# A change to a kernel

A Trainium2 kernel in raw Bass. Each change is traced through the code before it is run; then its result is given, and at the end why.

## The inputs

From the reference program:

~~~python
D_MODEL = 1024
BATCH = 1
SEQ = 256
DEPTH = 2
NORM_EPS = 1e-6
GLA_HEADS = 4
GLA_DV = D_MODEL // 8
GLA_DK = GLA_DV // 2
GLA_LOWRANK = 16
GLA_TAU = 16.0
GLA_CHUNK = 64
NSA_HEADS = 8
NSA_KV_GROUPS = 2
NSA_HEAD_DIM = D_MODEL // 16
CMP_BLOCK = 32
CMP_STRIDE = 16
CMP_HIDDEN = 4 * NSA_HEAD_DIM
SEL_BLOCK = 64
N_SELECT = 8
WINDOW = 512
Q_BLOCK = 128
D_INNER = 2 * D_MODEL
SSM_HEAD_DIM = 64
SSM_HEADS = D_INNER // SSM_HEAD_DIM
SSM_GROUPS = 4
SSM_STATE = 128
CONV_K = 4
SSM_CHUNK = 64
CONV_CH = D_INNER + 2 * SSM_GROUPS * SSM_STATE
FFN_DENSE = ((8 * D_MODEL // 3 + 127) // 128) * 128
N_EXPERTS = 8
TOP_K = 2
FFN_EXPERT = 7 * D_MODEL // 2
N_EVEN = (DEPTH + 1) // 2
N_ODD = DEPTH // 2
HYB_SPLITS = (GLA_HEADS * GLA_DK, GLA_HEADS * GLA_DK, GLA_HEADS * GLA_DV, GLA_LOWRANK, GLA_HEADS * GLA_DV,
              NSA_HEADS * NSA_HEAD_DIM, 6 * NSA_KV_GROUPS * NSA_HEAD_DIM, 3 * NSA_HEADS)
HYB_IN = sum(HYB_SPLITS)
SSM_SPLITS = (D_INNER, CONV_CH, SSM_HEADS)
def setup_inputs(seed=0):
    out = dict(first_inputs(seed))
    for name, value in second_inputs(seed + 1).items():
        if name != "x":
            out[name + "_2"] = value
    return out
def setup_inputs(seed=0):
    import zlib
    import numpy as np
    out = dict(_drawn_inputs(seed))
    spreads = {}
    factors = {'gla_gk_bias': 5.784,
     'gla_out_norm': 2.71,
     'nsa_cmp_pe': 5.432,
     'dense_mod_b': 3.024,
     'ssm_conv_b': 5.208,
     'ssm_d': 3.36,
     'moe_mod_b': 2.785,
     'norm1_g_2': 3.643,
     'ev_conv_b_2': 8.0,
     'ev_ln_g_2': 7.684,
     'ev_ln_b_2': 8.0,
     'ev_lq1_2': 6.696,
     'ev_lk1_2': 8.0,
     'ev_lq2_2': 8.0,
     'ev_lk2_2': 8.0,
     'ev_subln_g_2': 6.443,
     'od_hy_short_b_2': 8.0,
     'od_hy_b1_2': 8.0,
     'od_hy_freq1_2': 8.0,
     'od_hy_b2_2': 8.0,
     'od_hy_freq2_2': 8.0,
     'od_dn_alog_f_2': 8.0,
     'od_dn_dtb_f_2': 6.907,
     'od_dn_dtb_b_2': 3.666,
     'od_dn_norm_g_2': 8.0}
    for name, (base, spread) in spreads.items():
        noise = np.random.default_rng([zlib.crc32(name.encode()), seed]).standard_normal(out[name].shape)
        drawn = base * np.exp(spread * noise) if base else spread * noise
        out[name] = jnp.asarray(drawn.astype(out[name].dtype))
    for name, factor in factors.items():
        out[name] = (out[name] * factor).astype(out[name].dtype)
    return out
~~~

## The kernel

This version passes the check below. Parts that the changes do not touch are left out, as marked.

~~~python
from contextlib import ExitStack
import concourse.bass as bass
from concourse import mybir
import numpy as np
F32 = mybir.dt.float32
F32R = mybir.dt.float32r
U32 = mybir.dt.uint32
I32 = mybir.dt.int32
ALU = mybir.AluOpType
ACT = mybir.ActivationFunctionType
AX = mybir.AxisListType
MUL, ADD, SUB, MAX, MIN = ALU.mult, ALU.add, ALU.subtract, ALU.max, ALU.min
# ... lines 13 to 16 left out
ARENA = 24300
# ... lines 18 to 39 left out
    at, n = {}, 0
    for name, k in table:
        at[name] = (n, k)
# ... lines 43 to 56 left out
    def __init__(self, ap, name, before):
        self.ap, self.name, self.before = ap, name, before
class Counts:
    def __init__(self, nc, ctx, banks):
        self.nc, self.ctx, self.banks = nc, ctx, banks
        self.sems, self.value, self.emptied, self.freed = {}, {}, {}, {}
        self.ends, self.bank_of, self.signaller, self.counting = {}, {}, {}, True
        self.restart()
# ... lines 65 to 70 left out
    def take(self, *name, keep=False):
        while self.turn % 8 in self.kept.values():
            self.turn += 1
        i = self.turn % 8
        self.turn += 1
        b = Bank(self.banks[i], name, self.held_by[i])
        self.held_by[i] = name
        self.bank_of[name] = self.banks[i]
        if keep:
            self.kept[name] = i
        return b
# ... lines 82 to 92 left out
    def __init__(self, g, counts, who):
        self.g, self.c, self.who = g, counts, who
        self.n, self.seen, self.mine = {}, {}, None
# ... lines 96 to 99 left out
    def wait_ge(self, *name):
        if not self.c.counting:
            self._wait(*self.c.value[name])
        return self
# ... lines 104 to 112 left out
    def done(self, *name, empties=None, frees=()):
        sem = name[0].split(".")[0] + "_" + WHO[self.who]
        self.n[sem] = self.n.get(sem, 0) + 1
        self.mine = (sem, self.n[sem])
        if self.c.counting:
            assert len(name) == 1 or name not in self.c.value, name
            assert self.c.signaller.setdefault(name[0], self.who) == self.who, name
            self.c.value[name] = self.mine
            if empties is not None:
                self.c.emptied.setdefault(empties, []).append(self.mine)
            for i in frees:
                self.c.freed.setdefault(i, []).append(self.mine)
        return self.c.sem(sem), 1
# ... lines 126 to 146 left out
class Memory:
    def __init__(self, nc, ctx, n, size=ARENA, parts=()):
        self.at, self.size = 0, size
        self.ap = ctx.enter_context(nc.sbuf_tensor(f"AR{n}", [128, size], F32))
        self.fr = [ctx.enter_context(nc.sbuf_tensor(f"FR{n}_{i}", [128, k], F32R)) for i, k in enumerate(parts)]
    def get(self, size, pat=None, **kw):
        a = self.ap[:, self.at:self.at + size]
        self.at += size
        assert self.at <= self.size, self.at
        return a.rearrange(pat, **kw) if pat else a
class Stage:
# ... lines 158 to 168 stand in the diff
            name, nt, _ = self.left[0]
            self.step(name, nt // 2, self.j)
            self.j += 1
            if self.j > nt // 2:
                self.left.pop(0)
                self.j = 0
    def finish(self, name):
        while any(m[0] == name for m in self.left):
            self.go()
class Line:
    def __init__(self, groups):
        self.groups = groups
        self.sums = [(v, 14 * v + i, t) for v, k in enumerate(groups) for i in range(14) for t in range(k)]
        self.steps = len(self.sums) // 4
        self.at, self.last_up = {}, {}
        for c, (_, n, _) in enumerate(self.sums):
            self.at.setdefault(n, c)
            self.last_up[n] = c // 4
# ... lines 187 to 203 left out
        names, at, last = [], {}, {}
# ... lines 205 to 209 left out
        for step in range(self.steps + 3):
# ... lines 211 to 222 left out
def ssm_steps(n):
# ... lines 224 to 232 stand in the diff
        order.extend([name] * n)
    def step(name, slots, j):
        if j < slots:
            load(name)
    bg = Background(step)
    bg.finish("hyb_mod")
    for u in range(9):
        load("hyb_in")
        bg.go(hybrid_steps(u))
    load("cmp_w1", 4)
# ... lines 243 to 249 stand in the diff
    bg.finish("dense_mod")
    names = []
    for n in range(12):
        names += ["dense_g", "dense_u"] * (n < 11) + ["dense_d"] * (n > 0)
    made, used = 0, 0
# ... lines 255 to 260 stand in the diff
    for n in range(12):
# ... lines 262 to 265 left out
        if n:
# ... lines 267 to 272 stand in the diff
    for i in range(8):
        load("ssm_out")
        bg.go(i >= 2)
    bg.finish("moe_mod")
    bg.finish("ada0")
    order.extend(name for name, _ in RANKED.slots()[0])
    bg.finish("ada0")
    load("ev_in", 8)
# ... lines 281 to 285 left out
    for block in range(2):
# ... lines 287 to 294 left out
        names, made, used = [], 0, 0
# ... lines 296 to 306 left out
class Places:
    def __init__(self):
        self.key, self.count, self.holds = {}, {}, {}
    def add(self, place, key):
        self.key[place] = key
    def take(self, allowed, tag, key):
        place = min(allowed, key=lambda x: (self.key[x], x))
        before = self.holds.get(place)
        self.key[place], self.holds[place] = key, tag
        self.count[place] = self.count.get(place, 0) + 1
        return place, self.count[place], before
def program(nc, W, CS, SM, XIN, OUT):
    with ExitStack() as ctx:
        def sb(name, shape, dt=F32):
            return ctx.enter_context(nc.sbuf_tensor(name, shape, dt))
# ... lines 322 to 333 left out
        HT = sb("HT", [128, 8, 512])
        SC, SC2 = sb("SC", [128, 8]), sb("SC2", [128, 8, 2 * BATCH["ada0"] + 30])
# ... lines 336 to 342 stand in the diff
        landed2 = [ctx.enter_context(nc.semaphore(f"s_landed2_{i}")) for i in range(MORE)]
# ... lines 344 to 381 left out
        def sm(name, a=0, b=None, p=(0, 128)):
            o, k = so[name]
            return sml[p[0]:p[1], o + a:o + (k if b is None else b)]
# ... lines 385 to 398 left out
        def thin(g, out, w, rhs, ready=None, first=True):
            for k in range(8):
# ... lines 401 to 403 left out
                ins = g.matmul(out[q, :], w[:, k, 0:32], rhs(k), start=first and k < 4, stop=k >= 4, skip_group_check=True)
# ... lines 405 to 419 stand in the diff
            first_mod[name_] = n_mods
            n_mods += nt_ // 2
        def mod_pe(g, s):
            bank = {}
            def step(name, slots, j):
                nt, ncond = MN[name][0].shape[1:3]
                if j == 0:
                    bank[0] = counts.take("mod", name, keep=True)
                b = bank[0]
                n = first_mod[name] + j - 1
                if j == (name not in BATCH):
                    s.wait_emptied(b)
                def turned_batch():
                    per = BATCH[name]
                    rows = ncond * per
                    s.wait_ge("mod.mac", n)
# ... lines 436 to 444 left out
                def products():
                    i, r = slot(name, j), j % BATCH[name]
                    rows, made = condition(name, r)
# ... lines 448 to 455 left out
                elif j > 0:
# ... lines 457 to 463 stand in the diff
                nt, ncond = M.shape[1], M.shape[2]
                n = first_mod[name] + j
                if j < slots and name in BATCH:
                    if j % BATCH[name] == BATCH[name] - 1:
                        s.wait_ge("mod.thin", n)
                        g.tensor_copy(mrow[:, :], counts.bank("mod", name)[:, 256:512]).then_inc(*s.done("mod.mac", n))
# ... lines 470 to 499 left out
                else:
                    g.tensor_tensor(M[:, :, 0], b[:, 0:nt], bias_of[name], ADD).then_inc(*s.done("mod", name, empties=("mod", name)))
                for i, norm in enumerate(norms_of[name]):
# ... lines 503 to 509 stand in the diff
            for k, row in enumerate(tiles):
                wait(k)
                for i, (t, q) in enumerate(row):
# ... lines 513 to 575 left out
        def norm_dve(g, s, x, dst, weight, pair=None, M=None, shift_at=0, halves=(0,), between=None, first=None):
            for h in halves:
# ... lines 578 to 585 left out
                for k in range(10):
# ... lines 587 to 589 left out
                    if k >= 2 and pair is not None:
                        j = k - 2
                        s.wait_ge("norm.h", x, j, h)
                        g.scalar_tensor_tensor(out=pair[1][:, j, c], in0=HT[:, j, c], scalar=M[:, shift_at + j, h:h + 1], in1=pair[0][:, j, c].bitcast(F32),
                                               op0=ADD, op1=SUB).then_inc(*s.done("norm.lo", x, j, h))
        def mod_weight(name, i):
            return lambda k, h: MN[name][1][:, i, k, h:h + 1]
        def norm_done(s, x, halves=(0,)):
# ... lines 598 to 611 stand in the diff
            return [counts.take(x, m, keep=True) for m in range(4)]
        def down_slot(g, s, x, name, i, n, acc, rhs, ready, load=True, free=True, kks=(0, 1)):
# ... lines 614 to 634 left out
        def down_pe(g, s, x, name, n, rhs, ready, bg=None, load=True, free=True, later=None, steps=None):
# ... lines 636 to 641 left out
        def residual_dve(g, s, x, ready, M, gate_at, c=0):
            for m in range(8):
                s.wait_ge(*(("two", x, m // 2) if m < 6 else ready))
                ps = counts.bank(x, m // 2)[:, (m % 2) * 256:(m % 2) * 256 + 256]
                g.scalar_tensor_tensor(out=XT[:, c, m, :], in0=ps, scalar=M[:, gate_at + m, c:c + 1], in1=XT[:, c, m, :], op0=MUL,
                                       op1=ADD).then_inc(*s.done("res", x, m, empties=(x, m // 2) if m % 2 else None))
        class Splits:
            def __init__(self, x, names, fr, parts, get):
                self.x, self.names, self.parts, self.get = x, names, parts, get
                self.hi = fr[0][:, :].rearrange("p (r c) -> p r c", r=parts)
                self.lo = fr[1][:, :].rearrange("p (r c) -> p r c", r=parts)
                self.made, self.used = 0, 0
            def pair(self, i):
                return self.hi[:, i % self.parts, :], self.lo[:, i % self.parts, :]
# ... lines 656 to 685 left out
            def __init__(self, x, names, hi, released, get):
                self.x, self.names, self.hi, self.released, self.get = x, names, hi, released, get
                self.made = 0
            def pair(self, i):
                return self.hi(i)[0], ring_low[:, where[slot(*self.names[i])][0], :]
# ... lines 691 to 740 left out
        hy = Stage()
        m_ = memory(1, 25900)
        with ExitStack() as first:
            hy.low = first.enter_context(nc.sbuf_tensor("hy_low", [128, 25900], F32R))
        hy.hhi, hy.hlo = HT_low[:, :, 256:512], XT_low[:, 1, :, :]
# ... lines 746 to 751 stand in the diff
        hy.gt = m_.get(48, "p (t c) -> p t c", t=2)
        hy.rT = m_.get(1024, "p (k t) -> p k t", k=4)
        hy.qB = m_.get(1024, "p (k t) -> p k t", k=4)
        hy.K2 = m_.get(1024, "p (j g t) -> p j g t", j=2, g=2)
        hy.kS = [m_.get(256) for _ in range(2)]
        hy.vS = [m_.get(256, "p (t c) -> p t c", t=2) for _ in range(2)]
        hy.oA = m_.get(1024, "p (h t) -> p h t", h=4)
        hy.oB = m_.get(1024, "p (h t) -> p h t", h=4)
        hy.dec = m_.get(8, "p (k n) -> p k n", k=2)
        hy.ktm = m_.get(512, "p (t c) -> p t c", t=2)
        hy.AT = m_.get(1024, "p (x h c) -> p x h c", x=2, h=4)
        hy.SS = m_.get(768, "p (n k v) -> p n k v", n=3, k=2)
        hy.X = m_.get(1024, "p (j m c) -> p j m c", j=2, m=16)
        hy.cS = [m_.get(256) for _ in range(2)]
        hy.hT = m_.get(64, "p (k c) -> p k c", k=2)
        hy.hV = m_.get(256, "p (q k c) -> p q k c", q=2, k=2)
        hy.kc = m_.get(15)
        hy.vcz = m_.get(512, "p (h d) -> p h d", h=8)
        sc_at = m_.at
        hy.sc = [[m_.get(1024 * (q + 1), "p (h k) -> p h k", h=8) for _ in range(2)] for q in range(2)]
        hy.scc = [m_.get(128, "p (h k) -> p h k", h=8) for _ in range(2)]
        hy.PTc = [m_.get(128) for _ in range(2)]
        hy.mx = [m_.get(24, "p (b h) -> p b h", b=3) for _ in range(2)]
        hy.su = [m_.get(24, "p (b h) -> p b h", b=3) for _ in range(2)]
        hy.PT = [m_.get(2048, "p (h x q) -> p h x q", h=8, x=2)]
        mark_ = m_.at
        hy.high_at = {HY_K: mark_ - 2048, HY_Q: sc_at + 4096, HY_V: mark_ - 2048, HY_R: mark_ - 2048, HY_R + 1: mark_}
        hy.PT.append(m_.get(2048, "p (h x q) -> p h x q", h=8, x=2))
        m_.at = mark_
        hy.la = m_.get(512, "p (k t) -> p k t", k=2)
        hy.t1 = m_.get(512, "p (k t) -> p k t", k=2)
        hy.t2 = m_.get(512, "p (k t) -> p k t", k=2)
        hy.t3 = m_.get(512, "p (k t) -> p k t", k=2)
        hy.dist = cs("dist").rearrange("p (q k) -> p q k", q=2)
# ... lines 786 to 792 stand in the diff
# ... lines 793 to 803 left out
        def hybrid_pe(g, s, bg):
# ... lines 805 to 929 left out
            for u in (HY_SLC, HY_WIN):
                keys_values(u)
# ... lines 932 to 938 stand in the diff
# ... lines 939 to 953 left out
            for x in range(2):
                for k in range(2):
                    for o in range(2):
                        ins = mm(g, b[o].ap[:, (2 * x + k) * 128:(2 * x + k) * 128 + 128],
                                 [(hy.kd[half(o), k, x * 128:x * 128 + 128], hy.qd[half(o), k, x * 128:x * 128 + 128])])
# ... lines 959 to 965 stand in the diff
            s.wait_ge("hy.ktm").wait_ge("hy.pr", HY_V).wait_ge("hy.pr", HY_V + 1)
            for n in range(3):
                b = counts.take("hy.ss", n)
                s.wait_emptied(b)
                for h in range(4):
                    ins = mm(g, b.ap[half(h % 2), (h // 2) * 128:(h // 2) * 128 + 128],
# ... lines 972 to 978 stand in the diff
# ... lines 979 to 985 left out
            for h in range(4):
                s.wait_emptied(b[h])
                for x in range(2):
                    g.matmul(b[h].ap[:, x * 128:x * 128 + 128], hy.vtm[:, x, h * 128:h * 128 + 128], hy.AT[:, x, h, :], start=x == 0, stop=False,
                             skip_group_check=True)
# ... lines 991 to 1127 left out
        def hybrid_dve(g, s, bg):
# ... lines 1129 to 1179 left out
            s.wait_ge("hy.hhi")
# ... lines 1181 to 1187 stand in the diff
            g.tensor_tensor(hy.kte, ps, hy.la, MUL).then_inc(*s.done("hy.kte"))
# ... lines 1189 to 1200 left out
            for o in range(2):
                s.wait_ge("hy.at_ps", o).wait_ge("hy.padded")
                m = bc(cs("bdc").bitcast(U32).unsqueeze(1), (128, 2, 128))
                for x in range(2):
# ... lines 1205 to 1211 stand in the diff
                for k in range(2):
# ... lines 1213 to 1215 left out
                    else:
                        s.wait_ge("hy.ss", n - 1, k)
# ... lines 1218 to 1224 stand in the diff
            g.tensor_tensor(hy.vcz, bc(ps[:, 128:192].unsqueeze(1), (128, 8, 64)), bc(cs("hm").unsqueeze(2), (128, 8, 64)), MUL).then_inc(
# ... lines 1226 to 1278 left out
        de = Stage()
        m_ = memory(2, 2400, (4 * SLOT, 4 * SLOT, 2048, 2048, 1536, 1536))
        de.fr, (de.HH, de.HL) = m_.fr[0:2], m_.fr[2:4]
        de.d = [x[:, :].rearrange("p (r k t) -> p r k t", r=3, k=2) for x in m_.fr[4:6]]
        de.hid = [m_.get(512, "p (k t) -> p k t", k=2) for _ in range(2)]
        de.sg = [m_.get(256) for _ in range(2)]
        de.names = []
        for n_ in range(12):
# ... lines 1287 to 1295 stand in the diff
            acc = [counts.take("dn.down", m, keep=True) for m in range(4)]
            for n in range(12):
                if n < 11:
                    two = [w.next(), w.next()]
                    if n == 0:
                        b = [counts.take("dn.gu", 0, h) for h in range(2)]
                        s.wait_emptied(b[0]).wait_emptied(b[1]).wait_ge("dn.lo", two[1])
                        up3_by_k(g, s, "dense", 0, hs, [
                            (w.pair(two[0]), 0, b[0].ap[:, 0:256], True, None),
                            (w.pair(two[1]), 0, b[0].ap[:, 256:512], False, lambda: s.done("dn.gu", 0, 0)),
# ... lines 1306 to 1311 stand in the diff
                        for j in range(2):
                            s.wait_ge("dn.lo", two[j])
                            ins = up3(g, w.pair(two[j]), hs, h * 128, b.ap[:, j * 256:j * 256 + 256])
                            if h and j == 0:
                                ins.then_inc(*s.done("dn.used", two[0]))
# ... lines 1317 to 1331 left out
        def dense_act(g, s):
# ... lines 1333 to 1340 left out
            for n in range(12):
                if n < 11:
                    w.act(g, s, 3)
                    w.act(g, s, 2)
                    for h in range(2):
# ... lines 1346 to 1348 left out
                        g.activation(de.sg[h], counts.bank("dn.gu", n, h)[:, 0:256], ACT.Silu).then_inc(*s.done("dn.sg", n, h))
                    s.wait_ge("dn.hid", n, 1)
                    if n >= 3:
                        s.wait_ge("dn.used", dense_at(n - 2) + 2)
                    g.activation(de.d[0][:, n % 3, :, :], de.hid[n % 2], ACT.Copy).then_inc(*s.done("dn.d_hi", n))
# ... lines 1354 to 1363 stand in the diff
                    w.dve(g, s, 2)
                    for h in range(2):
                        s.wait_ge("dn.sg", n, h)
                        if n >= 2:
                            s.wait_ge("dn.d_lo", n - 2)
                        g.tensor_tensor(de.hid[n % 2][:, h, :], de.sg[h], counts.bank("dn.gu", n, h)[:, 256:512], MUL).then_inc(
# ... lines 1370 to 1372 left out
                    s.wait_ge("dn.d_hi", n).wait_ge("dn.hid", n, 1)
                    if n >= 3:
                        s.wait_ge("dn.used", dense_at(n - 2) + 2)
                    g.tensor_tensor(de.d[1][:, n % 3, :, :], de.hid[n % 2], de.d[0][:, n % 3, :, :].bitcast(F32), SUB).then_inc(*s.done("dn.d_lo", n))
# ... lines 1377 to 1383 stand in the diff
        with ExitStack() as first:
# ... lines 1385 to 1429 left out
        def mamba_pe(g, s, bg):
# ... lines 1431 to 1509 left out
# ... lines 1510 to 1515 stand in the diff
            s.wait_emptied(b)
            wait_slot(s, i)
            thin(g, b.ap[:, 0:256], by8(i), lambda k: HT[:, k, 0:256], lambda k: s.wait_ge("norm.h", "ssm", k, 0)).then_inc(*s.done("ma.dtS_ps", frees=(i,)))
# ... lines 1519 to 1560 left out
            for i in range(8):
# ... lines 1562 to 1567 left out
                if i < 2:
                    down_slot(g, s, "ma.down", "ssm_out", i, 8, acc, lambda k: ma.y[:, k, :], [("ma.g", 2 * i + 1)])
                else:
                    down_split(i, acc)
                bg.go((0, 1, 1, 1, 1, 1, 1, 0)[i])
            down_end("ma.down")
            s.mark("ma.end")
        def mamba_act(g, s):
            table_act(g, s)
            norm_act(g, s, "ssm", lambda h, k: s.wait_ge("res", "dn.down", k))
            shift_act(g, s, "ssm", MN["ssm_mod"][0], 0)
            s.wait_marks("dn.end")
# ... lines 1580 to 1648 left out
# ... lines 1649 to 1654 stand in the diff
# ... lines 1655 to 1726 left out
            gated(1)
            rstd_dve(g, s, "ma.rms3", 13, 2)
            low(1)
            bg.go()
            gated(2)
            gated(3)
            low(2)
            low(3)
            for n in range(11, 15):
                bg.go()
                w.make_dve(g, s, n + ma.early)
            bg.go()
            residual_dve(g, s, "ma.down", ("ma.used", 13), MN["ssm_mod"][0], 16)
            s.mark("ma.end")
        mo = Stage()
        m_ = memory(4, 25900)
# ... lines 1743 to 1909 left out
            def up(b):
                sums = line.sums[4 * b:4 * b + 4]
                bank = counts.take(p + ".gu", b)
                s.wait_emptied(bank)
                for e, _, _ in sums:
                    s.wait_ge(p + ".g", e, 1)
                for j, h in enumerate(line.halves(b)):
                    name = ("moe_a", "moe_b")[h]
                    w, used_up = {}, []
                    for n in line.rounds(b):
                        at, landing, tag = weight(p, name, n)
                        w[n] = at.rearrange("p (k c) -> p k c", k=4)
                        if b == line.at[n] // 4:
                            g.wait_ge(*landing)
                        if b == line.last_up[n]:
                            used_up.append(tag)
                    for k in range(4):
                        for i, (e, n, t) in enumerate(sums):
                            ins = g.matmul(bank.ap[group(i), :], mo.hg[e % 2][:, 4 * h + k, group(t)], w[n][:, k, :], start=j == 0 and k == 0,
                                           stop=j == 1 and k == 3, skip_group_check=True)
                    ins.then_inc(*s.done(p + ".up", b, j, frees=used_up))
# ... lines 1931 to 1999 left out
            def up(b):
                s.wait_ge(p + ".up", b, 1)
                if b >= 2:
                    s.wait_ge(p + ".hu", b - 2)
                g.activation(mo.sg[b % 2], counts.bank(p + ".gu", b)[:, 0:256], ACT.Silu).then_inc(*s.done(p + ".sg", b))
# ... lines 2005 to 2025 left out
        def experts_dve(g, s, p, key, gate, load_flag=None):
# ... lines 2027 to 2031 left out
            def up(b):
                s.wait_ge(p + ".sg", b)
                if b >= 2:
                    s.wait_ge(p + ".turn", (b - 2) // 2 * 2)
                g.tensor_tensor(mo.hu[b % 2], mo.sg[b % 2], counts.bank(p + ".gu", b)[:, 256:512], MUL).then_inc(*s.done(p + ".hu", b, empties=(p + ".gu", b)))
# ... lines 2037 to 2059 left out
                    g.scalar_tensor_tensor(out=XT[:, 0, m, :], in0=ps, scalar=MN["moe_mod"][0][:, 16 + m, 0:1], in1=XT[:, 0, m, :], op0=MUL,
                                           op1=ADD).then_inc(*s.done(p + ".res", e, m, empties=(p + ".scat", e, m // 2) if m % 2 else None))
# ... lines 2062 to 2081 left out
            def __init__(self, g, s):
                self.g, self.s = g, s
            def load(self):
                self.s.wait_ge("mo.flag")
                self.v = self.g.value_load(mo.flag[0:1, 0:1], min_val=0, max_val=1)
# ... lines 2087 to 2129 left out
        m_ = memory(5, 25952)
# ... lines 2131 to 2147 left out
        m_.at = 25952 - 4096
# ... lines 2149 to 2160 left out
        def even_pe(g, s, bg):
# ... lines 2162 to 2217 left out
            def out(c, i, ready):
                down_slot(g, s, f"ev.down{c}", "ev_out", i, 4, acc[c], lambda k: (ev.C if k < 4 else ev.oD)[:, k % 4, c * 256:c * 256 + 256], ready,
                          load=c == 0, free=c == 1)
# ... lines 2221 to 2244 left out
            tokens(1)
# ... lines 2246 to 2252 stand in the diff
                    values(t - 3)
# ... lines 2254 to 2276 left out
        def even_act(g, s):
            def gate(p):
# ... lines 2279 to 2361 left out
        def even_dve(g, s, bg):
# ... lines 2363 to 2408 left out
            for t in range(17):
# ... lines 2410 to 2415 left out
                if t >= 1:
# ... lines 2417 to 2421 left out
                    s.own().tensor_tensor(ev.su[:, c + 1:c + 2], ev.su[:, c + 1:c + 2], lam[:, 3:4], MUL).then_inc(*s.done("ev.cmb", i, 1))
# ... lines 2423 to 2429 stand in the diff
                    s.own().tensor_tensor(ev.C, ev.C, bc(ev.R.unsqueeze(1), (128, 4, 512)), SUB).then_inc(*s.done("ev.cent"))
# ... lines 2431 to 2434 left out
                if t in (9, 10):
                    m = slice(2 * (t - 9), 2 * (t - 9) + 2)
# ... lines 2437 to 2442 stand in the diff
                s.wait_ge(f"ev.rms{x // 2}.wide", x % 2).wait_ge("ev.osq", x)
# ... lines 2444 to 2462 left out
        def mlp_ready(s, q):
# ... lines 2464 to 2473 stand in the diff
                for r in range(17):
# ... lines 2475 to 2491 left out
                    if r:
                        i = w.next()
# ... lines 2494 to 2499 stand in the diff
# ... lines 2500 to 2503 left out
        def mlp_act(g, s, q):
# ... lines 2505 to 2513 left out
            for c in range(T // 256):
                for r in range(17):
# ... lines 2516 to 2538 left out
# ... lines 2539 to 2545 stand in the diff
                w.make_dve(g, s, 3)
                residual_dve(g, s, "od.down", ("down", "od.down", 3), MN["ada1"][0], 16)
            if q == 0:
                fold_dve(g, s, p)
            norm_dve(g, s, p, HT, mod_weight(f"ada{q}", 1), mlp_pairs(q), MN[f"ada{q}"][0], 24, first=lambda: w.make_dve(g, s, 1))
            if q == 0:
                w.make_dve(g, s, 3)
                residual_dve(g, s, "ev.down1", ("down", "ev.down1", 3), MN["ada0"][0], 16, 1)
            for c in range(T // 256):
                for r in range(17):
                    n = 16 * c + r
                    if r < 16:
# ... lines 2558 to 2563 left out
                        if n >= 3:
                            s.wait_ge(p + ".used", m.at[f"m{q}_2", n - 3])
                        g.tensor_tensor(m.d[1][:, n % 3, :, :], x, m.d[0][:, n % 3, :, :].bitcast(F32), SUB).then_inc(*s.done(p + ".d_lo", n))
# ... lines 2567 to 2572 stand in the diff
                        norm_dve(g, s, "odd", HT, mod_weight("ada1", 0))
                    if n == 4 and q == 0:
# ... lines 2575 to 2581 stand in the diff
# ... lines 2582 to 2625 left out
        od.at = [x.rearrange("p (x h c) -> p x h c", x=2, h=4) for x in (kv_[:, 3072:3584], RN[:, :])]
# ... lines 2627 to 2634 left out
        od.S = [[kv_[:, 1024 * d + 512 * i:1024 * d + 512 * i + 512].rearrange("p (h v) -> p h v", h=4) for i in range(2)] for d in range(2)]
# ... lines 2636 to 2645 left out
            def __init__(self):
                self.slots = [slot("od_in", i) for i in range(4, 15)]
                self.made = 0
            def pair(self, u):
                h = u % 2 * 128
                return od.his[u % 4], ring_low[:, where[self.slots[u // 2]][0], :].rearrange("p (k c) -> p k c", k=8)[:, :, h:h + 128]
# ... lines 2652 to 3442 left out
        def sync(g, s):
# ... lines 3444 to 3475 left out
            for k in (0, 2, 4, 6):
                s.wait_ge("norm.x", "fin1", k + 1, 0)
                g.dma_start(OUT.rearrange("(k p) t -> p k t", p=128)[:, k:k + 2, :], XT[:, 0, k:k + 2, :]).then_inc(s_out, 16)
# ... lines 3479 to 3499 stand in the diff
            final_dve(g, s, "fin0", sm("final_norm"))
# ... lines 3501 to 3507 stand in the diff
# ... lines 3508 to 3538 left out
        counts.counting = False
# ... lines 3540 to 3624 left out
    I = np.concatenate([2 * np.cos(th), -2 * sn], 1) / 512
    I[:, 0] = 1.0 / 512
    I[:, 256] = alt / 512
    I = I.T
    tile = lambda m: m.reshape(-1, 128, m.shape[1]).transpose(1, 0, 2).reshape(128, -1)
    f = np.float32
    hi, lo = np.log(1e-2) / 0.3, np.log(1e-2) / 1.5
# ... lines 3632 to 3677 left out
def weights(x):
    g = {k: np.asarray(v) for k, v in x.items()}
    def up(w, a=0, b=None):
        w = w[:, a:b]
        n = -(-w.shape[1] // 256) * 256
        if n != w.shape[1]:
            w = np.concatenate([w, np.zeros((w.shape[0], n - w.shape[1]), np.float32)], 1)
        return w.reshape(8, 128, n // 256, 256).transpose(2, 1, 0, 3).reshape(n // 256, 128, SLOT)
# ... lines 3686 to 3696 left out
# ... lines 3697 to 3704 stand in the diff
        "dense_g": up(gu, 0, F), "dense_u": up(gu, F), "dense_d": down(g["dense_w_down"][0]),
        "ssm_in": cat([up(si, 5120), up(si, 4096, 5120), up(si, 2048, 4096), up(si, 0, 2048)]), "ssm_out": down(g["ssm_w_out"][0]),
# ... lines 3707 to 3734 left out
~~~

## The check

Each version is built for the chip and then run in the instruction-level simulator with its race detector on. The run must end, and the outputs must be finite and agree with the reference within bounds. A version can fail by a data race, a semaphore race, a deadlock, NaN or inf, wrong values, a read of memory that it has not written, or a refusal by the build. The simulator fills memory that was never written with NaN and refuses most reads of bytes that still belong to an earlier tile.

## Change 1, to the kernel above

~~~diff
--- before.py
+++ after.py
@@ -158,11 +158,13 @@
     pass
 def three(l, r):
     return [(l[0], r[0]), (l[0], r[1]), (l[1], r[0])]
-MODS = (("hyb_mod", 16, 1), ("hyb_gate", 8, 1), ("dense_mod", 24, 1), ("ssm_mod", 24, 1), ("moe_mod", 24, 1), ("ada0", 48, 2), ("ada1", 48, 2))
-BATCH = {"hyb_mod": 8, "dense_mod": 12, "ada0": 12, "ada1": 12}
+MODS = (("hyb_mod", 16, 1), ("hyb_gate", 8, 1), ("dense_mod", 16, 1), ("ssm_mod", 24, 1), ("moe_mod", 24, 1), ("ada0", 48, 2), ("ada1", 40, 2),
+        ("dense_gate", 8, 1), ("ada1_gate", 8, 2))
+LATER = ("dense_gate", "ada1_gate")
+BATCH = {"hyb_mod": 8, "dense_mod": 8, "ada0": 12, "ada1": 10, "dense_gate": 4, "ada1_gate": 4}
 class Background:
-    def __init__(self, step):
-        self.left, self.step, self.j = list(MODS), step, 0
+    def __init__(self, step, names=None):
+        self.left, self.step, self.j = [m for m in MODS if (m[0] in names if names else m[0] not in LATER)], step, 0
     def go(self, n=1):
         while n and self.left:
             n -= 1
@@ -224,9 +226,9 @@
     return 0 if n == 0 or 6 < n <= 12 and n % 2 == 0 else 1
 ATTENTION_STEPS = 14
 def early_step(block, c, r):
-    return 1 if block == 0 and c == 0 and r < 23 - ATTENTION_STEPS else 0
+    return 1 if block == 0 and c == 0 and r < 19 - ATTENTION_STEPS else 0
 def hybrid_steps(u):
-    return 0 if u < 2 else 2 if 5 <= u < 8 else 1
+    return 0 if u < 2 else 2 if u == 5 else 1
 def schedule():
     order = []
     def load(name, n=1):
@@ -243,7 +245,7 @@
     bg.go(2)
     for u in range(3):
         load("hyb_in")
-        bg.go(2)
+        bg.go(2 if u == 2 else 1)
     for i in range(4):
         load("hyb_out")
         bg.go((2, 2, 1, 0)[i])
@@ -255,6 +257,10 @@
     def ahead(n):
         nonlocal made, used
         while made < min(used + 1 + n, len(names)):
+            if names[0] == "dense_g" and made == 2:
+                load("dense_gate", 4)
+            if names[0] == "m1_1" and made == 3:
+                load("ada1_gate", 4)
             load(names[made])
             made += 1
         used += 1
@@ -267,6 +273,7 @@
             ahead(3)
         bg.go(n > 0)
     bg.finish("ssm_mod")
+    bg.go(3)
     for n in range(21):
         load("ssm_in")
         bg.go(ssm_steps(n))
@@ -336,7 +343,7 @@
         RN = sb("RN", [128, 512])
         RT = sb("RT", [128, 40])
         macc, mrow = sb("macc", [128, 2, 2, 256]), sb("mrow", [128, 256])
-        MN = {n: (sb("M_" + n, [128, nt, c]), sb("N_" + n, [128, 2, 8, c])) for n, nt, c in MODS}
+        MN = {n: (sb("M_" + n, [128, nt, c]), sb("N_" + n, [128, 2, 8, c]) if nt > 8 else None) for n, nt, c in MODS}
         banks = [ctx.enter_context(nc.psum_tensor(f"ps{i}", [128, 512], F32)) for i in range(8)]
         counts = Counts(nc, ctx, banks)
         landed = [ctx.enter_context(nc.semaphore(f"s_landed{i}")) for i in range(RING + MORE)]
@@ -405,15 +412,15 @@
             return ins
         def proj_tm(g, i, c0, n, out, t0):
             return mm(g, out, [(HT[:, k, t0:t0 + 128], by8(i)[:, k, c0:c0 + n]) for k in range(8)])
-        bias_of = {"hyb_mod": sm("hyb_mod_b"), "hyb_gate": sm("hyb_gate_b"), "dense_mod": sm("dense_mod_b"), "ssm_mod": sm("ssm_mod_b"),
-                   "moe_mod": sm("moe_mod_b"), "ada0": sm("ada_b0"), "ada1": sm("ada_b1")}
-        norms_of = {"hyb_mod": [sm("hyb_norm")], "hyb_gate": [], "dense_mod": [sm("dense_norm")], "ssm_mod": [sm("ssm_norm")],
+        bias_of = {"hyb_mod": sm("hyb_mod_b"), "hyb_gate": sm("hyb_gate_b"), "dense_mod": sm("dense_mod_b", 0, 16), "dense_gate": sm("dense_mod_b", 16, 24), "ssm_mod": sm("ssm_mod_b"),
+                   "moe_mod": sm("moe_mod_b"), "ada0": sm("ada_b0"), "ada1": sm("ada_b1", 0, 40), "ada1_gate": sm("ada_b1", 40, 48)}
+        norms_of = {"hyb_mod": [sm("hyb_norm")], "hyb_gate": [], "dense_gate": [], "ada1_gate": [], "dense_mod": [sm("dense_norm")], "ssm_mod": [sm("ssm_norm")],
                     "moe_mod": [sm("moe_norm")], "ada0": [sm("norm1", 0, 8), sm("norm2", 0, 8)],
                     "ada1": [sm("norm1", 8, 16), sm("norm2", 8, 16)]}
         def condition(name, i):
             if MN[name][0].shape[2] == 1:
                 return hy.SC1[:, :, 11 - i:43 - i], ("silu", "first")
-            at = 2 * (BATCH[name] - 1 - i)
+            at = 22 - 2 * i
             return SC2[:, :, at:at + 32], ("silu",)
         first_mod, n_mods = {}, 0
         for name_, nt_, _ in MODS:
@@ -457,7 +464,7 @@
                     sums()
                 if j == slots:
                     counts.drop("mod", name)
-            return Background(step)
+            return [Background(step, names) for names in (None, LATER[0:1], LATER[1:2])]
         def mod_dve(g, s):
             def step(name, slots, j):
                 M, N = MN[name]
@@ -503,7 +510,7 @@
                     for c in range(ncond):
                         s.own().scalar_tensor_tensor(out=N[:, i, :, c], in0=M[:, 8 + 24 * i:16 + 24 * i, c], scalar=1.0,
                                                      in1=norm, op0=ADD, op1=MUL).then_inc(*s.done("mod", name, i, c))
-            return Background(step)
+            return [Background(step, names) for names in (None, LATER[0:1], LATER[1:2])]
         def sums_pe(g, s, x, tiles, wait):
             b = counts.take(x + ".sums")
             s.wait_emptied(b)
@@ -598,14 +605,20 @@
             for h in halves:
                 s.wait_ge("norm.h", x, 7, h)
         def up3_by_k(g, s, x, h, hs, parts):
-            for k in range(8):
-                s.wait_ge("norm.lo", x, k, h)
-                for i, (pair, c0, out, begins, signal) in enumerate(parts):
-                    v = [p.rearrange("p (k c) -> p k c", k=8)[:, k, c0:c0 + 128] for p in pair]
-                    for j, (l, r) in enumerate(three(v, [q[:, k, :] for q in hs])):
-                        ins = g.matmul(out, l, r, start=k == 0 and j == 0 and begins, stop=k == 7 and j == 2, skip_group_check=True)
-                    if k == 7 and signal is not None:
-                        ins.then_inc(*signal())
+            for k in range(9):
+                if k < 8:
+                    s.wait_ge("norm.h", x, k, h)
+                    for pair, c0, out, begins, _ in parts:
+                        for j in range(2):
+                            v = pair[j].rearrange("p (k c) -> p k c", k=8)[:, k, c0:c0 + 128]
+                            g.matmul(out, v, hs[0][:, k, :], start=k == 0 and j == 0 and begins, stop=False, skip_group_check=True)
+                if k:
+                    s.wait_ge("norm.lo", x, k - 1, h)
+                    for pair, c0, out, _, signal in parts:
+                        v = pair[0].rearrange("p (k c) -> p k c", k=8)[:, k - 1, c0:c0 + 128]
+                        ins = g.matmul(out, v, hs[1][:, k - 1, :], start=False, stop=k == 8, skip_group_check=True)
+                        if k == 8 and signal is not None:
+                            ins.then_inc(*signal())
         def down_order(last):
             return [(kk, m) for m in range(8) for kk in range(2)] if last else [(kk, m) for kk in range(2) for m in range(8)]
         def down_begin(x):
@@ -746,6 +759,7 @@
         hy.qd = m_.get(512, "p (k t) -> p k t", k=2)
         hy.kd = m_.get(512, "p (k t) -> p k t", k=2)
         hy.kte = m_.get(512, "p (k t) -> p k t", k=2)
+        hy.SC1 = m_.get(8 * 43, "p (k c) -> p k c", k=8)
         hy.vtm = m_.get(1024, "p (t c) -> p t c", t=2)
         hy.lr = m_.get(256)
         hy.gS = m_.get(256)
@@ -786,7 +800,6 @@
         hy.cmpb = cs("cmpb").rearrange("p (q h k) -> p q h k", q=2, h=8)
         hy.cmpm = cs("cmpm").rearrange("p (q k) -> p q k", q=2)
         hy.sq = hy.AT.rearrange("p x h c -> p (x h c)")
-        hy.SC1 = m_.get(8 * 43, "p (k c) -> p k c", k=8)
         hy.bend = hy.t2.rearrange("p k (n c) -> p (k n) c", c=64)[:, :, 63:64]
         hy.names = [("hyb_in", u) for u in (HY_K, HY_Q, HY_V, HY_R, HY_R + 1)]
         def hybrid_high(i):
@@ -932,7 +945,7 @@
                 bg.go(1 if u == HY_SLC else 2)
             for u in (HY_K, HY_Q):
                 rows3(u)
-                bg.go(2)
+                bg.go()
             scores(0, 0)
             scores(0, 1)
             tokens3(HY_V)
@@ -959,7 +972,7 @@
                         if x + k == 2:
                             ins.then_inc(*s.done("hy.at_ps", o))
             tokens(HY_V + 1)
-            bg.go(2)
+            bg.go()
             scores(1, 1)
             for j in range(2):
                 compressed_sum(j)
@@ -972,7 +985,7 @@
                              [(hy.ktm[half(n % 2), n // 2, h * 64:h * 64 + 64], hy.vtm[half(n % 2), n // 2, h * 128:h * 128 + 128])])
                 ins.then_inc(*s.done("hy.ss_ps", n))
             rows3(HY_R)
-            bg.go(2)
+            bg.go()
             w2 = sm("cmp_w2").rearrange("p (j k d) -> p j k d", j=2, k=2)
             b = counts.take("hy.kvc")
             s.wait_emptied(b).wait_ge("hy.hT").wait_ge("hy.hV", 1)
@@ -1181,7 +1194,7 @@
             g.tensor_tensor(hy.hlo, HT[:, :, 0:256], hy.hhi.bitcast(F32), SUB).then_inc(*s.done("hy.hlo"))
             bg.go(3)
             w.make_dve(g, s, 1)
-            bg.go(4)
+            bg.go(2)
             w.make_dve(g, s, 2)
             ps = pair2(counts.bank("hy.in", HY_K))
             s.wait_ge("hy.in", HY_K).wait_ge("hy.le")
@@ -1205,7 +1218,7 @@
                     g.copy_predicated(hy.AT[:, x, o:4:2, :], m, counts.bank("hy.at", o)[:, x * 256:x * 256 + 256].rearrange("p (k c) -> p k c", k=2)).then_inc(
                         *(s.done("hy.at", o, empties=("hy.at", o)) if x else s.done("hy.at0", o)))
             w.make_dve(g, s, 4)
-            bg.go(2)
+            bg.go()
             scores(1, 1)
             for n in range(3):
                 s.wait_ge("hy.ss_ps", n).wait_ge("hy.dec")
@@ -1218,7 +1231,7 @@
                         g.scalar_tensor_tensor(out=hy.SS[:, n, k, :], in0=hy.SS[:, n - 1, k, :], scalar=hy.dec[:, k, n:n + 1], in1=ps, op0=MUL,
                                                op1=ADD).then_inc(*s.done("hy.ss", n, k, empties=("hy.ss", n)))
             w.make_dve(g, s, 5)
-            bg.go(2)
+            bg.go()
             ps = counts.bank("hy.kvc")
             s.wait_ge("hy.kvc_ps")
             g.tensor_copy(hy.kc, ps[:, 0:15]).then_inc(*s.done("hy.kc"))
@@ -1287,9 +1300,10 @@
             de.names += [("dense_g", n_), ("dense_u", n_)] * (n_ < 11) + [("dense_d", n_ - 1)] * (n_ > 0)
         def by_k(x):
             return x[:, :].rearrange("p (k t) -> p k t", k=8)
-        def dense_pe(g, s, bg):
+        def dense_pe(g, s, bg, gate):
             norm_pe(g, s, "dense")
             bg.finish("dense_mod")
+            gate.go(4)
             s.wait_marks("hy.end")
             w = Splits("dn", de.names, de.fr, 4, from_ring)
             hs = [by_k(x) for x in (de.HH, de.HL)]
@@ -1306,6 +1320,7 @@
                             (w.pair(two[0]), 128, b[1].ap[:, 0:256], True, lambda: s.done("dn.used", two[0])),
                             (w.pair(two[1]), 128, b[1].ap[:, 256:512], False, lambda: s.done("dn.used", two[1]))])
                         bg.go()
+                        gate.go()
                     for h in range(2 if n else 0):
                         b = counts.take("dn.gu", n, h)
                         s.wait_emptied(b)
@@ -1354,10 +1369,11 @@
                 if n:
                     w.act(g, s, 3)
             s.mark("dn.end")
-        def dense_dve(g, s, bg, w):
+        def dense_dve(g, s, bg, w, gate):
             bg.finish("dense_mod")
             s.wait_marks("hy.end")
             norm_dve(g, s, "dense", HT, mod_weight("dense_mod", 0), (by_k(de.HH), by_k(de.HL)), MN["dense_mod"][0], 0)
+            gate.go(4)
             for n in range(12):
                 if n < 11:
                     w.dve(g, s, 3)
@@ -1377,7 +1393,8 @@
                 if n:
                     w.dve(g, s, 3)
                 bg.go(n > 0)
-            residual_dve(g, s, "dn.down", ("dn.used", len(de.names) - 1), MN["dense_mod"][0], 16)
+                gate.go(n == 1)
+            residual_dve(g, s, "dn.down", ("dn.used", len(de.names) - 1), MN["dense_gate"][0], 0)
             s.mark("dn.end")
         ma = Stage()
         m_ = memory(3, 25500, (384,))
@@ -1510,6 +1527,7 @@
             sums_bank = [None]
             norm_pe(g, s, "ssm")
             bg.finish("ssm_mod")
+            bg.go(3)
             s.wait_marks("dn.end")
             i = slot("ssm_in", 0)
             b = counts.take("ma.dtS")
@@ -1649,6 +1667,7 @@
             s.mark("ma.end")
         def mamba_dve(g, s, bg):
             bg.finish("ssm_mod")
+            bg.go(3)
             norm_dve(g, s, "ssm", HT, mod_weight("ssm_mod", 0))
             s.wait_marks("dn.end")
             g.memset(ma.raw[:, :, 0:3], 0.0).then_inc(*s.done("ma.pad"))
@@ -2246,7 +2265,7 @@
             for t in ev_steps:
                 if t < 16:
                     scores(t)
-                bg.go(2 <= t < 2 + ATTENTION_STEPS)
+                bg.go(4 <= t < 4 + ATTENTION_STEPS)
                 if 2 <= t < 18:
                     turned(t - 2)
                 if 3 <= t < 19:
@@ -2423,7 +2442,7 @@
                     s.own().tensor_scalar(ev.sc[i % 3][0][:, 0:n], ev.sc[i % 3][0][:, 0:n], ev.su[:, c:c + 1], None, MUL).then_inc(*s.done("ev.cmb", i, 2))
                     s.own().scalar_tensor_tensor(out=ev.sc[i % 3][0][:, 0:n], in0=ev.sc[i % 3][1][:, 0:n], scalar=ev.su[:, c + 1:c + 2],
                                                  in1=ev.sc[i % 3][0][:, 0:n], op0=MUL, op1=ADD).then_inc(*s.done("ev.p", i))
-                bg.go(2 <= t < 2 + ATTENTION_STEPS)
+                bg.go(4 <= t < 4 + ATTENTION_STEPS)
                 if t == 2:
                     s.wait_ge("ev.mean_ps")
                     g.tensor_scalar(ev.R, counts.bank("ev.mean")[:, :], 1.0 / 512, None, MUL).then_inc(*s.done("ev.mean", empties=("ev.mean",)))
@@ -2437,6 +2456,7 @@
                     s.wait_ge("ev.rstd", 1)
                     g.tensor_tensor(ev.C[:, m, :], ev.C[:, m, :], bc(RN[:, :].unsqueeze(1), (128, 2, 512)), MUL).then_inc(
                         *(s.done("ev.ln") if t == 10 else s.done("ev.ln0")))
+            bg.go()
             for x in range(4):
                 if x % 2 == 0:
                     rstd_dve(g, s, f"ev.rms{x // 2}", 9 + 4 * x, 8)
@@ -2464,10 +2484,11 @@
             return lambda h, k: s.wait_ge("res", f"ev.down{h}" if q == 0 else "od.down", k)
         def odd_ready(s):
             return lambda h, k: s.wait_ge("res", f"m0.down{h}", k)
-        def mlp_pe(g, s, q, bg):
+        def mlp_pe(g, s, q, bg, gate=None):
             m, p, T = ml[q], f"m{q}", 512 - 256 * q
             if q:
                 norm_pe(g, s, p)
+                gate.go(4)
             w = Splits(p, m.names, m.fr, PARTS, from_ring)
             for c in range(T // 256):
                 hs = [x[:, :, c * 256:c * 256 + 256] for x in mlp_pairs(q)]
@@ -2494,6 +2515,8 @@
                         s.wait_ge(p + ".lo", i).wait_ge(p + ".d_lo", n - 1)
                         down3(g, s, f"{p}.down{c}", w.pair(i), r - 1, 16, acc, [x[:, (n - 1) % 3, :, :] for x in m.d]).then_inc(*s.done(p + ".used", i))
                     bg.go(early_step(q, c, r))
+                    if q and r == 1:
+                        gate.go()
                     if n == 5 and q == 0:
                         norm_pe(g, s, p, (1,))
                     if n == 16 + 9:
@@ -2539,7 +2562,7 @@
                     if n == 7 and q == 0:
                         shift_act(g, s, p, MN[f"ada{q}"][0], 24, mlp_pairs(q)[0], (1,))
             s.mark(p + ".end")
-        def mlp_dve(g, s, q, bg):
+        def mlp_dve(g, s, q, bg, gate=None):
             m, p, T = ml[q], f"m{q}", 512 - 256 * q
             w = Splits(p, m.names, m.fr, PARTS, from_ring)
             if q:
@@ -2567,6 +2590,8 @@
                     if r:
                         w.dve(g, s, 2)
                     bg.go(early_step(q, c, r))
+                    if q and r in (1, 2):
+                        gate.go(4 if r == 1 else 1)
                     if n == 16 + 8:
                         fold_dve(g, s, "odd")
                     if n == 16 + 11:
@@ -2575,7 +2600,8 @@
                         fold_dve(g, s, p, 1)
                     if n == 7 and q == 0:
                         norm_dve(g, s, p, HT, mod_weight(f"ada{q}", 1), mlp_pairs(q), MN[f"ada{q}"][0], 24, (1,))
-                residual_dve(g, s, f"{p}.down{c}", (p + ".used", m.at[f"m{q}_2", 16 * c + 15]), MN[f"ada{q}"][0], 40, c)
+                residual_dve(g, s, f"{p}.down{c}", (p + ".used", m.at[f"m{q}_2", 16 * c + 15]), MN["ada1_gate" if q else "ada0"][0],
+                             0 if q else 40, c)
             s.mark(p + ".end")
         od = Stage()
         m_ = memory(7, 25900)
@@ -3479,21 +3505,21 @@
             s.barrier("end")
             g.wait_ge(s_out, 64)
         def tensor(g, s):
-            bg = mod_pe(g, s)
+            bg, dense_gate, last_gate = mod_pe(g, s)
             hybrid_pe(g, s, bg)
-            dense_pe(g, s, bg)
+            dense_pe(g, s, bg, dense_gate)
             mamba_pe(g, s, bg)
             moe_pe(g, s, bg)
             even_pe(g, s, bg)
             mlp_pe(g, s, 0, bg)
             odd_pe(g, s, bg)
-            mlp_pe(g, s, 1, bg)
+            mlp_pe(g, s, 1, bg, last_gate)
             norm_pe(g, s, "fin1")
             s.barrier("end")
         def vector(g, s):
-            bg = mod_dve(g, s)
+            bg, dense_gate, last_gate = mod_dve(g, s)
             w = hybrid_dve(g, s, bg)
-            dense_dve(g, s, bg, w)
+            dense_dve(g, s, bg, w, dense_gate)
             mamba_dve(g, s, bg)
             moe_dve(g, s, bg)
             fold_dve(g, s, "fin0")
@@ -3501,7 +3527,7 @@
             even_dve(g, s, bg)
             mlp_dve(g, s, 0, bg)
             odd_dve(g, s, bg)
-            mlp_dve(g, s, 1, bg)
+            mlp_dve(g, s, 1, bg, last_gate)
             final_dve(g, s, "fin1", sm("final_g"))
             s.barrier("end")
         def scalar(g, s):
@@ -3697,8 +3723,8 @@
     gu, ex = g["dense_w_gu"][0], g["moe_w_gu"][0]
     ab = ex.reshape(8, 2, 4, 128, 2, 14, 256).transpose(1, 0, 5, 3, 2, 4, 6).reshape(2, 112, 128, SLOT)
     return {
-        "hyb_mod": up(g["hyb_mod_w"][0], 0, 2048), "hyb_gate": up(g["hyb_mod_w"][0], 2048), "dense_mod": up(g["dense_mod_w"][0]), "ssm_mod": up(g["ssm_mod_w"][0]),
-        "moe_mod": up(g["moe_mod_w"][0]), "ada0": up(g["ada_w_2"][0]), "ada1": up(g["ada_w_2"][1]),
+        "hyb_mod": up(g["hyb_mod_w"][0], 0, 2048), "hyb_gate": up(g["hyb_mod_w"][0], 2048), "dense_mod": up(g["dense_mod_w"][0], 0, 2048), "dense_gate": up(g["dense_mod_w"][0], 2048), "ssm_mod": up(g["ssm_mod_w"][0]),
+        "moe_mod": up(g["moe_mod_w"][0]), "ada0": up(g["ada_w_2"][0]), "ada1": up(g["ada_w_2"][1], 0, 5120), "ada1_gate": up(g["ada_w_2"][1], 5120),
         "hyb_in": cat([up(low), up(w, 2064, 2320), up(qb), up(w, 2320, 2832), up(w, 256, 512), up(w, 0, 256), up(w, 512, 1024), up(w, 1040, 1552)]),
         "cmp_w1": cat([up(c[j, i * 1024:i * 1024 + 1024]) for j in range(2) for i in range(2)]),
         "hyb_out": down(g["hyb_w_out"][0]),
~~~

### Trace

1. Diff, in order.
   - `MODS`: `dense_mod` 24→16, `ada1` 48→40, plus `dense_gate` 8 and `ada1_gate` 8. `BATCH` gets new sizes and `Background` takes a name filter.
   - `early_step`, `hybrid_steps` and the `bg.go` counts in `schedule`, hybrid, mamba and even change.
   - `ahead` loads four gate slots.
   - `MN` has no N where nt is 8. Bias, norm and `condition` tables change.
   - `mod_pe` and `mod_dve` return three Backgrounds.
   - `up3_by_k` is reordered.
   - `hy.SC1` moves behind `hy.kte`.
   - `dense_*` and `mlp_*` gain `gate.go`. The residuals read the gate M tensors.
   - `weights` splits its columns.

2. Background counts. Steps per name are nt//2+1.
   - Main list before: 9+5+13+13+13+25+25. Now: 9+5+9+13+13+25+21.
   - Schedule in hybrid, after `finish("hyb_mod")`: the u steps give 0,0,1,1,1,2,1,1,1 = 8, then 2, then 1+1+2 = 4, then 5, so 19. `hyb_gate` and `dense_mod` need 14, so `ssm_mod` has run 5 steps. The old numbers, 23 against 18, also leave 5.
   - The PE cuts (K, Q, V+1, R) match these, and DVE's `bg.go(4)`→`bg.go(2)` matches K and Q.

3. `condition`. SC2 is 2*12+30 = 54 columns wide. `at = 22 - 2 * i` gives 22 for i=0, 4 for i=9 and 0 for i=11, so the slice ends at 54 at most. For batch 12 this equals the old formula. For batches 10 and 4 the row is still 2i. SC1 uses 11-i with width 43, and i ≤ 7 fits.

4. Is SC1 overwritten while `dense_gate` reads it after PE's hybrid work?
   - In the hybrid arena qd, kd and kte fill 0..1535, so SC1 is 1536..1879.
   - The dense AR has 2400 columns; hid takes 1024 and sg 512, ending at 1536. The FR parts follow the 2400.
   - SC1 sits in the unused gap, so nothing in the dense stage touches it. The hybrid total is unchanged, since 344 columns only moved, and `high_at` follows `sc_at` and `mark_`. Closed.

5. `up3_by_k`.
   - k=0 does hi·hi and lo·hi with start only on the first product of a bank whose `begins` is true.
   - k=1 adds hi·lo of column block 0 after `norm.lo` 0. k=8 performs only block 7's hi·lo, with stop and the signal.
   - The three products per k are those of `three`. `norm.h` guards `hs[0]`, because `norm_dve` itself waits for it before subtracting `pair[0]`. The PSUM flags accumulate as the Trainium skill's PSUM page states: only the first matmul clears the bits. Closed.

6. Gate M tensors. N is None only where `norms_of` is empty, so it is never indexed. The biases are 16:24 and 40:48. `residual_dve` reads column 0+m of `dense_gate`. The write at n=1 precedes PE signals that depend on later `dn.d_lo`, and the residual waits for those. Closed.

7. Gate batch handshake in dense.
   - PE `gate.go(4)` runs j=0..3. DVE `gate.go(4)` before its loop runs j=3's copy into `mrow`, signalling `mod.mac`.
   - PE's `gate.go()` in the n=0 branch is j=4: it turns the batch, and at `if j == slots: counts.drop("mod", name)` it drops the bank.
   - DVE's j=4, the add into M with `empties=("mod", name)`, runs at `gate.go(n == 1)`, the end of iteration 1.

8. Which PSUM bank does PE take next after the drop?
   - `take` walks `turn % 8`, skipping kept banks. Call the gate's bank C (taken at j=0, `keep=True`). Step 2 shows `ssm_mod` holding a bank S.
   - After C, `acc = [counts.take("dn.down", m, keep=True) for m in range(4)]` takes four. Kept: C, S and four, so six.
   - n=0 takes `dn.gu` 0,0 and 0,1: the remaining two, A and B. All eight are now visited.
   - `bg.go()` at n=0 continues `ssm_mod` and takes nothing. Were S not yet held, this call would take the eighth bank, with the same result.
   - `gate.go()` drops C. At n=1, h=0, `counts.take("dn.gu", n, h)` starts after B; S and the accumulators are skipped, so the first free bank is C, unless A or B precede it.
   - They cannot: the turn has gone from C through every other bank exactly once, so C comes first in cyclic order.

9. Does the wait on C close?
   - `take` builds the Bank with `self.held_by[i]`, here ("mod","dense_gate"), and PE runs `s.wait_emptied(b)` before any n=1 product. The only signaller of that emptying is DVE's j=4.
   - DVE reaches it after the n=1 body, which executes `s.wait_ge("dn.sg", n, h)` with n=1. ACT signals `dn.sg` 1,h from an activation that reads `counts.bank("dn.gu", n, h)`, the bank PE has yet to fill.
   - So PE waits for DVE's gate add, DVE waits for ACT's silu of n=1, and ACT waits for PE's `dn.gu` 1,0. PE issues in program order and has no other path. The cycle holds for any timing.

10. Same test in the last MLP. The gate takes C, and the accumulators take four. If r=0, r=1 and r=2 take one bank each, C returns at r=3. DVE empties it at r=2, so that one closes. Its `mod.mac` wait at PE r=1 is met by DVE `gate.go(4)` at r=1, which follows splits with earlier uses.

11. Even: the PE window t=4..17 is 14 steps. DVE has t=4..16, 13, plus the added `bg.go()`, so 14. Mamba's added 3 appear in schedule, PE and DVE alike. `ahead` loads each gate set once, at made==2 and made==3.

12. Weighing: arithmetic, layout and step counts agree. The one fault is step 9's three-engine cycle over the `dense_gate` bank, reached early in the dense stage on every schedule. Left-out lines of the dense loop could only alter it by taking another bank at n=0, and none is shown. The forecast is a run that stops in the dense stage.

Verdict before the run: it deadlocks (chance of passing: 14 in 100).

### Result

The version failed with a data race.

~~~text
PsumBankConflict: PSUM bank conflict (core 0): PE WRITE(ps2) and the earlier DVE READ(ps2) both use PSUM bank 2, partitions 0-31, and nothing orders them: the earlier instruction is DVE instruction #246 and engine PE is only synchronized with DVE instructions through #245.
Prior Instruction I-31698 : DVE TensorCopy wait:S[s_mod_pe]>=30 out=[dt.float32@mrow_set:[[256, 128], [1, 256]]] in=[dt.float32@ps2_set+256:[[512, 128], [1, 256]]]  update:S[s_mod_dve]++1
Current Instruction I-5474 :  PE Matmult wait:S[s_mod_dve]>=88 out=[dt.float32@ps2_set+8:[[512, 128], [1, 1]]] in=[dt.float32@cst_set+128:[[3975, 128], [1, 1]], dt.float32@macc_set:[[1024, 128], [1, 128]]] start_tensor_calc=True stop_tensor_calc=True tile_size=(128, 128) tile_position=(0, 0) 
~~~

## Trying a fix

PE's `Matmult` writes ps2 column 8 from `macc` with no order after DVE #246, which copies ps2 columns 256 to 511 into `mrow`. Column 8 is likely `ssm_mod` j=5, slot 4's sum; the copy is a batch's. `bank` in `mod_pe` holds one entry, `bank[0]`. Five `ssm_mod` steps run, then the added `gate.go(4)` in `dense_pe` stores the `dense_gate` bank there, so `bg.go()` at n=0 writes `ssm_mod` sums into it. Each name needs its own entry. Step 9's cycle comes later and is real: `dn.gu` 1,0 needs the bank that DVE empties only after n=1. DVE must empty it at n=0. The last MLP has the same lag, so its final gate step moves to r=1.

~~~diff
--- before.py
+++ after.py
@@ -432,6 +432,6 @@
                 nt, ncond = MN[name][0].shape[1:3]
                 if j == 0:
-                    bank[0] = counts.take("mod", name, keep=True)
-                b = bank[0]
+                    bank[name] = counts.take("mod", name, keep=True)
+                b = bank[name]
                 n = first_mod[name] + j - 1
                 if j == (name not in BATCH):
@@ -1394,5 +1394,5 @@
                     w.dve(g, s, 3)
                 bg.go(n > 0)
-                gate.go(n == 1)
+                gate.go(n == 0)
             residual_dve(g, s, "dn.down", ("dn.used", len(de.names) - 1), MN["dense_gate"][0], 0)
             s.mark("dn.end")
@@ -2591,6 +2591,6 @@
                         w.dve(g, s, 2)
                     bg.go(early_step(q, c, r))
-                    if q and r in (1, 2):
-                        gate.go(4 if r == 1 else 1)
+                    if q and r == 1:
+                        gate.go(5)
                     if n == 16 + 8:
                         fold_dve(g, s, "odd")
~~~

Keyed by name, `ssm_mod` keeps its own bank while `dense_gate` is open. PE's gate step at n=0 needs only the `mod.mac` that DVE gives before its loop, so DVE can empty the bank at the end of n=0, before PE needs it at n=1. At r=1 DVE gives the copy before it waits for the turned batch. Left-out lines may share other state between the Backgrounds, or the ring's order may stall; neither is evident. Chance of passing: 72 in 100.

The patched version deadlocked.

~~~text
DeadlockException: Deadlock detected!
simulate(): machine quiescent with 19 timeline(s) still parked — deadlock:
  Core 0: PE waits for ACT, ACT waits for PE.
  The program has branches, so an instruction said to be still to come may never run.
  Core 0: PE is stuck at I-11939 (Matmult, kernel.py:402): s_mo_act (Sem166) is 80 and must be >= 81. ACT I-37336 (Activation, kernel.py:2018) would add 1, but ACT is stuck at it; 26 more instructions would add to it.
  Core 0: ACT is stuck at I-37336 (Activation, kernel.py:2018): s_mo_pe (Sem139) is 24
~~~

### A second try, on top of the first

The first fault is gone: the run passes the dense stage and stops later, on semaphores of the `mo` stage. PE waits for `s_mo_act` 81, which ACT's stuck activation would add, and ACT waits for PE to raise `s_mo_pe`. Both waits lie in left-out lines; likely a bank of PE's comes round too early. The dense takes keep their cyclic spacing. `ada0` has run 1 of 25 steps after dense, as before the change, but the added `bg.go(3)` makes it 4. So `ada0` finishes in mamba and `ada1` takes its kept bank there, where before `ada0` reached the `mo` stage at step 24 of 25. That gives `take` one more bank to skip in the `mo` stage. The repair must restore that timing alike in `schedule`, `mamba_pe` and `mamba_dve`; the gate split stays.

~~~diff
--- before.py
+++ after.py
@@ -274,5 +274,4 @@
         bg.go(n > 0)
     bg.finish("ssm_mod")
-    bg.go(3)
     for n in range(21):
         load("ssm_in")
@@ -1528,5 +1527,4 @@
             norm_pe(g, s, "ssm")
             bg.finish("ssm_mod")
-            bg.go(3)
             s.wait_marks("dn.end")
             i = slot("ssm_in", 0)
@@ -1668,5 +1666,4 @@
         def mamba_dve(g, s, bg):
             bg.finish("ssm_mod")
-            bg.go(3)
             norm_dve(g, s, "ssm", HT, mod_weight("ssm_mod", 0))
             s.wait_marks("dn.end")
~~~

With the three calls gone, mamba and the `mo` stage walk the Background as the passing kernel did, and `ada1` starts from the same point. That should return the bank order there. The risk is that the stall comes from another shift, such as a different spacing left by the hybrid stage, or that the moved even window or the last gate hides a further fault. The odds are about even. Chance of passing: 52 in 100.

The patched version passed the check.

The run confirms that the stall in the `mo` stage goes when the three `bg.go(3)` calls go; the patched version was not run on a chip. It does not confirm that a reused bank closed that cycle: the try guessed at left-out lines, also over the dense spacing. The `bank[name]` line cures the race. The gate moves to n=0 and r=1 were never tested alone. Given up: the three earlier Background steps.

## Why change 1 failed

The rule that decides the race is that a step resumed after another name's step has to write its own bank, and a closure shared by several Backgrounds does not give that under one fixed key. Before the change a single Background finished each name before it began the next, so one key was enough.

The columns differ, but the PSUM page of the Trainium skill says any TensorE write and VectorE read in one bank and quadrant collide if they overlap in time. A chip would risk error 1004 and bad reads, and the misplaced sums are wrong regardless of timing.

For the later stall the rule is that an engine may not wait for a signal whose sender still waits for work that the same engine issues later. The runs tie it to the three added Background steps; the lines that close the cycle are left out.

The trace in hindsight. Step 8 stopped short: "`bg.go()` at n=0 continues `ssm_mod` and takes nothing" is true as a count of banks taken, but the step assumed that `ssm_mod` still wrote bank S and never asked which bank `b` named. The lines `bank = {}` and `b = bank[0]` were printed, as was the order `bg.go()` then `gate.go()`.

Step 6 checked the M tensors and step 7 the gate's handshake alone. Neither followed the interleaving, so step 12's "The one fault" is false.

Step 9's cycle on the reused gate bank looks sound from the printed lines, but no run met it: the race came first, and both patches already had DVE's last gate step at n=0. Step 10's bank counts for the last MLP rested on an "if" and were never established; the patched version runs that gate's last DVE step at r=1.

Step 11 found mamba's added 3 alike in `schedule`, PE and DVE, which is true. Equal counts did not show that the later stages still run with those steps taken early, and the first try's run deadlocked in the `mo` stage.

To carry over. When one step generator becomes several that interleave, check each variable its closure keeps between steps, such as `bank[0]`, and name the physical bank each resumed step writes. When background steps move earlier, equal counts on every engine are not enough: recheck the waits of the stages after them, those that come from the bank order among them.
